# A change to a kernel

A Trainium2 kernel in Tile. Each change is traced through the code before it is run; then its result is given, and at the end why.

## The inputs

From the reference program:

~~~python
D_MODEL = 1024
BATCH = 1
SEQ = 1024
DEPTH = 1
ATT_HEADS = 8
HEAD_DIM = 64
ATT_WIDTH = ATT_HEADS * HEAD_DIM
CONV_GROUPS = 8
CONV_WIDTH = D_MODEL - ATT_WIDTH
CONV_K = 3
FFN_CONV_K = 3
D_FF = 2816
Q_BLOCK = 128
RMS_EPS = 1e-6
IN_COLS = 3 * ATT_WIDTH + 3 * CONV_WIDTH + 2 * D_MODEL
IN_SPLITS = (ATT_WIDTH, 2 * ATT_WIDTH, 3 * ATT_WIDTH,
             3 * ATT_WIDTH + CONV_WIDTH, 3 * ATT_WIDTH + 2 * CONV_WIDTH,
             3 * ATT_WIDTH + 3 * CONV_WIDTH, 3 * ATT_WIDTH + 3 * CONV_WIDTH + D_MODEL)
kernel_name = "hybrid_stickbreak_shortconv_convffn"
_drawn_inputs = setup_inputs
def setup_inputs(seed: int = 0) -> dict:
    key = jax.random.key(seed)
    ks = jax.random.split(key, 14)
    f32 = jnp.float32
    def nrm(k, shape, fan_in):
        return jax.random.normal(k, shape, f32) * (fan_in ** -0.5)
    def gain(k):
        return 1.0 + 0.05 * jax.random.normal(k, (DEPTH, D_MODEL), f32)
    return {
        "x": jax.random.normal(ks[0], (BATCH, SEQ, D_MODEL), f32),
        "norm_mix_pre": gain(ks[1]),
        "w_in": nrm(ks[2], (DEPTH, D_MODEL, IN_COLS), D_MODEL),
        "conv_mix_w": nrm(ks[3], (DEPTH, CONV_K, CONV_WIDTH), CONV_K),
        "w_att_branch": nrm(ks[4], (DEPTH, ATT_WIDTH, D_MODEL), ATT_WIDTH),
        "w_conv_branch": nrm(ks[5], (DEPTH, CONV_WIDTH, D_MODEL), CONV_WIDTH),
        "w_out": nrm(ks[6], (DEPTH, D_MODEL, D_MODEL), D_MODEL),
        "norm_mix_post": gain(ks[7]),
        "norm_ffn_pre": gain(ks[8]),
        "w_up": nrm(ks[9], (DEPTH, D_MODEL, 2 * D_FF), D_MODEL),
        "conv_ffn_w": nrm(ks[10], (DEPTH, FFN_CONV_K, 2 * D_FF), FFN_CONV_K),
        "w_down": nrm(ks[11], (DEPTH, D_FF, D_MODEL), D_FF),
        "norm_ffn_post": gain(ks[12]),
    }
def setup_inputs(seed=0):
    import zlib
    import numpy as np
    out = dict(_drawn_inputs(seed))
    spreads = {}
    factors = {}
    for name, (base, spread) in spreads.items():
        noise = np.random.default_rng([zlib.crc32(name.encode()), seed]).standard_normal(out[name].shape)
        drawn = base * np.exp(spread * noise) if base else spread * noise
        out[name] = __import__('jax').numpy.asarray(drawn.astype(out[name].dtype))
    for name, factor in factors.items():
        out[name] = (out[name] * factor).astype(out[name].dtype)
    return out
~~~

## The kernel

This version passes the check below. Parts that the changes do not touch are left out, as marked.

~~~python
from contextlib import ExitStack
import concourse.bass as bass
import concourse.tile as tile
from concourse import mybir
from concourse.bass import ds
from concourse.masks import make_identity
F16 = mybir.dt.float16
BF16 = mybir.dt.bfloat16
F32 = mybir.dt.float32
I32 = mybir.dt.int32
AF = mybir.ActivationFunctionType
ALU = mybir.AluOpType
AX = mybir.AxisListType
P = 128
T = 1024
D = 1024
KD = D // P
NH = 512
FF = 2816
NFF = FF // P
EPS = 1e-6
GROUPS = (2, 4, 4, 4, 4, 4)
KH = KD // 2
ENGINES = {mybir.EngineType.PE, mybir.EngineType.Activation, mybir.EngineType.DVE, mybir.EngineType.SP}
PASSES = ((0, 0), (0, 1), (1, 0))
class Layer:
    def __init__(self, tc, a):
        self.tc, self.nc, self.a = tc, tc.nc, a
    def slot(self, shape, dt, name):
        return self.slab.tile(shape, dt, tag="s", name=name)
    def small(self, name, w=8, keep=False):
        if keep:
            return self.const.tile([P, w], F32, tag=f"k_{name}", name=name, bufs=1)
        return self.smp.tile([P, w], F32, tag="sm", name=name)
    def junk(self, name):
        return self.junkp.tile([P, D], BF16, tag="junk", name=name)
    def sumsq(self, src, acc, name, w=D):
        self.nc.scalar.activation(self.junk(f"jk_{name}")[:, :w], src, AF.Square, accum_out=acc)
    def scale_of(self, sm, n, keep=False, slack=0):
        return self.scale_pow(*self.scale_mm(*self.scale_sum(sm, n, keep)), slack)
    def scale_sum(self, sm, n, keep=False):
# ... lines 42 to 56 left out
        ps = pool.tile(shape, F32, tag=tag, name=f"pr{self.nsc}")
        self.nc.tensor.matmul(ps[:, 0:1], self.ones, rb, start=True, stop=True)
        return r, ps
    def scale_pow(self, r, ps, slack=0):
# ... lines 61 to 68 left out
    def split(self, dst, src, s, name):
        self.nc.scalar.activation(dst[:, 0, :], src, AF.Copy, scale=s)
        self.nc.vector.scalar_tensor_tensor(dst[:, 1, :], src, s, dst[:, 0, :], ALU.mult, ALU.subtract)
    def mul(self, out, x, y):
        self.nc.vector.tensor_tensor(out, x, y, ALU.mult)
    def wfetch(self, name, srcs, pools=None, after=None):
        nc = self.nc
        ws, wst = (pools or (self.ws, "ws", self.wh, "wh"))[:2]
        sm = self.small(f"sm_{name}", w=8)
        st = []
        for i, src in enumerate(srcs):
# ... lines 80 to 86 left out
    def wsplit(self, name, sm, st, pools=None):
        nc = self.nc
        wh, wht = (pools or (self.ws, "ws", self.wh, "wh"))[2:]
        s, inv = self.scale_of(sm, len(st), keep=len(st) > 1)
        out = []
        for i, t in enumerate(st):
            w = wh.tile([P, 2, D], F16, tag=wht, name=f"wh_{name}_{i}")
            if name[:2] in self.pool_split:
                nc.gpsimd.tensor_scalar(t, t, s, 0.0, ALU.mult, ALU.add)
                nc.scalar.activation(w[:, 0, :], t, AF.Copy)
                nc.gpsimd.tensor_tensor(w[:, 1, :], t, w[:, 0, :], ALU.subtract)
            else:
                self.split(w, t, s, f"{name}_{i}")
            out.append(w)
        return out, inv
# ... lines 102 to 128 left out
    def plan_two(self, steps, names, at, when=None):
        nc = self.nc
        src = [dict(self.wseq)[n][0] for n in names]
# ... lines 132 to 135 left out
            h[i] = self.ws.tile([P, D], F32, tag="ws", name=f"ws_{names[i]}")
# ... lines 137 to 153 left out
        def high(i):
            w = self.wh.tile([P, 2, D], F16, tag="wh", name=f"wh_{names[i]}")
            nc.scalar.activation(w[:, 0, :], h[i], AF.Copy, scale=h["r"][:, 2 + i:3 + i])
            self.wdone[names[i]] = [w], h["r"][:, 4 + i:5 + i]
        def low(i):
            w = self.wdone[names[i]][0][0]
            nc.vector.scalar_tensor_tensor(w[:, 1, :], h[i], h["r"][:, 2 + i:3 + i], w[:, 0, :],
                                           ALU.mult, ALU.subtract)
# ... lines 162 to 165 left out
    def rstd_of(self, src, name):
        nc = self.nc
        sm = self.small(f"r_{name}", w=8)
        self.sumsq(src, sm[:, 0:1], f"n_{name}")
        return self.rstd(sm)
    def rstd(self, sm):
        nc = self.nc
        nc.vector.tensor_scalar(sm[:, 1:2], sm[:, 0:1], 1.0 / D, EPS, ALU.mult, ALU.add)
        nc.gpsimd.tensor_tensor(sm[:, 2:3], sm[:, 1:2], self.neghalf, ALU.pow)
        return sm[:, 2:3]
    def gain_scale(self, g, name, slack=0):
        nc = self.nc
        sm = self.small(f"g_{name}", keep=True)
# ... lines 179 to 185 left out
    def to_hT(self, hT, xn, s, tt, pool, tag, name):
        nc = self.nc
        pt = pool.tile([P, KD, P], F32, tag=tag, name=f"pt_{name}")
        for k in range(KD):
            nc.tensor.transpose(pt[:, k, :], xn[:, ds(k * P, P)], self.ident)
        hi = hT[:, 0, :, ds(tt * P, P)]
        nc.scalar.activation(hi, pt, AF.Copy, scale=s)
# ... lines 193 to 203 left out
    def build(self):
        tc, nc, a = self.tc, self.nc, self.a
        win, wv, wup = a["w_in_nt"], a["w_v"], a["w_up_nt"]
        seq = [("v", [wv[i] for i in range(4)])]
# ... lines 208 to 225 left out
        with ExitStack() as top:
# ... lines 227 to 230 left out
            self.ws = top.enter_context(tc.tile_pool(name="wsp", bufs=4))
            self.wh = top.enter_context(tc.tile_pool(name="whp", bufs=8))
            self.hp = top.enter_context(tc.tile_pool(name="hp", bufs=1))
            self.o16p = top.enter_context(tc.tile_pool(name="o16p", bufs=4))
# ... lines 235 to 237 left out
            self.ident = c.tile([P, P], F32, tag="ident", name="ident")
# ... lines 239 to 245 left out
            self.neghalf = c.tile([P, 1], F32, tag="neghalf", name="neghalf")
# ... lines 247 to 260 left out
    def mixer(self, mid):
        tc, nc, a = self.tc, self.nc, self.a
        hT = self.hp.tile([P, 2, KD, T], F16, tag="hT", name="hT")
        with ExitStack() as ph1:
# ... lines 265 to 271 left out
            pat = pha.enter_context(tc.tile_pool(name="pat", bufs=1, space=bass.MemoryType.PSUM))
            gb = self.slot([P, D], F32, "g_pre")
            xt, xr_, hs, wv = {}, {}, {}, []
# ... lines 275 to 320 left out
            def norm_turn(tt):
                pt = pat.tile([P, 2, NH], F32, tag="z", name=f"pt_pre{tt}", bufs=2)
                pt = pt.rearrange("p two (k t) -> p (two k) t", t=P)
# ... lines 324 to 329 left out
            def keep_busy(n):
                pw = pat.tile([P, NH], F32, tag="o", name="pw", bufs=1)
# ... lines 332 to 339 left out
            for i in range(4):
                rv.append(self.o16p.tile([P, D], F32, tag="o16", name=f"ws_v_{i}"))
# ... lines 342 to 344 left out
            wv += [self.wh.tile([P, 2, D], F16, tag="wh", name=f"wh_v_{i}") for i in range(4)]
# ... lines 346 to 395 left out
            def v_products(tt, q, ks):
                hi, wi = q
# ... lines 398 to 415 left out
            low = norm_turn(1)
# ... lines 417 to 427 left out
            low = norm_turn(2)
# ... lines 429 to 450 left out
            sgn = self.small("sgn", w=32, keep=True)
            smy = self.small("smy", w=16, keep=True)
            ys = {}
# ... lines 454 to 456 left out
            def qk_tile(j, which):
                w, inv = self.wdone[f"{which}{j}"]
# ... lines 459 to 462 left out
                for c in range(2):
# ... lines 464 to 467 left out
                    sl = ds(c * NH, NH)
# ... lines 469 to 478 left out
            def conv_tile(j):
# ... lines 480 to 482 left out
                for n, which in enumerate(("cc", "cx", "cb")):
                    w, inv = self.wdone[f"{which}{j}"]
# ... lines 485 to 493 left out
                    for c in range(2):
                        ps = pm.tile([P, NH], F32, tag="pm", name=f"p{which}{j}_{c}")
                        yield from self.cm_half(w[0], hT, ps, c)
                        sl = ds(c * NH, NH)
# ... lines 498 to 524 left out
                    def f():
                        t = self.slot([P, 2, T], F16, f"p16_{j}")
                        self.split(t, pf[j], h["s"], f"p{j}")
                        acts[0].append(t)
# ... lines 529 to 531 left out
            sig = {}
            def gate0(which, bi):
                w, inv = self.wdone[f"{which}0"]
# ... lines 535 to 541 left out
            def branch(bi, d, pm):
                which = ("wc", "wa")[bi]
                name = f"{which}{d // 2}"
                w, inv = self.wdone[name]
# ... lines 546 to 570 left out
            def scores(u, tt, tl):
                j, i, lo, nm = u["j"], tt, u["lo"], f"{u['nm']}{tl}"
                s = stk[j]
                W = min(NH, (i + 1) * P - lo)
# ... lines 575 to 585 left out
            def scan(t):
# ... lines 587 to 591 left out
                for h in range(2):
                    rev = R[:, h, 0:W][:, ::-1]
                    first = self.edge[:, NH - W:][:, ::-1] if u["top"] else self.zero.broadcast_to([P, W])
# ... lines 595 to 599 left out
            def weigh(t):
                W = t["W"]
# ... lines 602 to 615 left out
            def products(u):
                j, p, lo, NB = u["j"], u["p"], u["lo"], u["nb"]
                c = p // 2
                first = p % 2 == 0 and u["top"]
# ... lines 620 to 636 left out
                if p % 2 == 1 and u["end"]:
# ... lines 638 to 640 left out
                    sl = ds(c * NH, NH)
# ... lines 642 to 654 left out
            first = -56
# ... lines 656 to 677 left out
            lo_, hi_ = ds(0, NH), ds(NH, NH)
# ... lines 679 to 682 left out
            def add(out, x, y):
                nc.vector.tensor_tensor(out, x, y, ALU.add)
            def high(dst, src):
                nc.scalar.activation(dst[:, 0], src, AF.Copy)
            def low(dst, src):
                sub(dst[:, 1], src, dst[:, 0])
# ... lines 689 to 761 left out
        self.xp = self.top.enter_context(tc.tile_pool(name="xp", bufs=4))
        self.h7p = self.top.enter_context(tc.tile_pool(name="h7p", bufs=1))
        self.pz = pm = self.top.enter_context(tc.tile_pool(name="pz", bufs=8, space=bass.MemoryType.PSUM))
        self.sum_psum = (pm, [P, NH], "pm")
        m16 = []
        with ExitStack() as ph2:
            hB = self.h7p.tile([P, 2, 3, KH, NH], F16, tag="hB", name="hB")
            def plan_pair(steps, n, at):
# ... lines 770 to 787 left out
                def part(i, e):
                    ua, ug, s12 = self.praw[n][1:]
                    src = (ua, ug, s12, ua[:, hi_])[i]
                    w = h["w"][i] if i < 3 else h["w"][3][:, :, :NH]
                    if e == 0:
                        nc.scalar.activation(w[:, 0], src, AF.Copy, scale=h["s"])
                    else:
                        nc.vector.scalar_tensor_tensor(w[:, 1], src, h["s"], w[:, 0], ALU.mult, ALU.subtract)
                        if i == 0:
                            sub(ua[:, hi_], ua[:, hi_], s12[:, hi_])
                plan = [(fetch, 0), (lambda: squares(0), 10), (lambda: squares(1), 12), (done, 12), (total, 17),
                        (lambda: self.pair_sums(n), 22), (across, 30), (power, 31)]
                plan += [(lambda i=i, e=e: part(i, e), 32 + 4 * i + 3 * e) for i in range(4) for e in range(2)]
                for f, g in plan:
                    steps.setdefault(at + g, []).append(f)
            def branches(*ds_):
                for d in ds_:
                    for _ in branch(1, d, pm):
                        pass
            def merge_m(d):
                for which, yw in (("gc", "wc"), ("ga", "wa")):
                    y = ys[yw, d]
                    nc.vector.tensor_tensor(y, y, sig[which, d], ALU.mult)
                m = ys["wa", d]
                nc.vector.tensor_tensor(m, m, ys["wc", d], ALU.add)
                return m
            def split_m(d, m):
                t = self.o16p.tile([P, 2, T], F16, tag="o16", name=f"m16_{d}") if d < 4 else \
                    self.slot([P, 2, T], F16, f"m16_{d}")
                self.split(t, m, s_m, f"m{d}")
                m16.append(t)
            self.inv_h = inv_h
            ms = []
            def gated(which, yw):
                y = ys[yw, 0]
                nc.vector.tensor_tensor(y, y, sig[which, 0], ALU.mult)
            def merged():
                add(ys["wa", 0], ys["wa", 0], ys["wc", 0])
                ms.append(ys["wa", 0])
            later = [(branch(0, d, pm), 8) for d in range(4, 8)] + [(branch(1, d, pm), 8) for d in range(6)]
            place(block_halves(0), [n_fill + g for g in (4, 5, 7, 9)])
            place(block_sums(1), [n_fill + g for g in (8, 10, 12, 14, 17)])
            place(block_halves(1), [n_fill + g for g in (14, 16, 19, 21)])
            place(late_blocks(0), [n_fill + g for g in (52, 54, 56, 58, 58, 60, 62, 64, 66)])
            plan_pair(steps, "g1", n_fill + 22)
            steps.setdefault(n_fill + 3, []).append(lambda: gated("gc", "wc"))
            steps.setdefault(n_fill + 45, []).append(lambda: gated("ga", "wa"))
            steps.setdefault(n_fill + 47, []).append(merged)
            with tc.manual_schedule(engines=ENGINES):
                for g, n in later:
                    for _ in range(n):
                        for f in steps.pop(state["done"], ()):
                            f()
                        next(g)
                        state["done"] += 1
                    next(g, None)
            assert not steps, sorted(steps)
            self.pair_fetch("g2")
# ... lines 846 to 852 stand in the diff
                p = gp[d]
                p.prod(1)
                if d > 1:
                    gp[d - 1].prod(4)
                if 1 < d < 7:
                    self.pair_split(f"g{d + 1}")
                    self.pair_fetch(f"g{d + 2}" if d < 6 else "u0")
                if d > 1:
                    ms.append(merge_m(d - 1))
                    if d >= 4:
                        split_m(d - 1, ms[d - 1])
                p.prod(6)
                p.prod(5)
                p.prod(2)
                if d == 1:
                    self.pair_split("g2")
                    self.pair_fetch("g3")
                p.prod(7)
                p.prod(3)
                sig["gc", d], sig["ga", d] = p.ca, p.cg
                self.pair_sums(f"g{d + 2}" if d < 6 else "u0") if d < 7 else None
                if d < 3:
                    branches(5 + d)
                if d == 2:
                    nc.vector.tensor_scalar(smy, smy, 2.0, None, ALU.mult)
                    s_m, inv_m = self.scale_of(smy, 16, keep=True)
                    split_m(0, ms[0])
                    split_m(1, ms[1])
                if d == 3:
                    split_m(2, ms[2])
# ... lines 883 to 987 stand in the diff
            g = max(g for g in range(len(GROUPS)) if self.ff0[g] <= f)
            if self.ff0[g] == f:
                self.dsums[g] = self.small(f"sm_dn{g}", keep=True)
            t = self.slot([P, D], F32, f"ds{f}")
            nc.sync.dma_start(t, self.a["w_down"][f])
            self.sumsq(t, self.dsums[g][:, f - self.ff0[g]:f - self.ff0[g] + 1], f"dn{f}")
        self.dpos += n
    dpos, dsums = 0, {}
    def bank(self, name):
# ... lines 997 to 1012 stand in the diff
        s, inv = self.scale_of(sm, 2, slack=1)
        w = [self.wh.tile([P, 2, D], F16, tag="wh", name=f"wh_{n}_{i}") for i in range(4)]
        self.split(w[0], ua, s, f"{n}_0")
        hi = ds(NH, NH)
        nc.vector.tensor_tensor(ua[:, hi], ua[:, hi], s12[:, hi], ALU.subtract)
        self.split(w[1], ug, s, f"{n}_1")
        self.split(w[2], s12, s, f"{n}_2")
        self.split(w[3][:, :, :NH], ua[:, hi], s, f"{n}_3")
        self.pw[n] = w, inv
    def ffn(self):
        tc, nc, a = self.tc, self.nc, self.a
        ff0 = self.ff0
        f16, invd, yacc, draw = {}, {}, [None] * 8, self.dsums
        ng = len(GROUPS)
        def f_split(g):
            smf, ft = smfs[g], fts[g]
            s, inv = self.scale_of(smf, GROUPS[g], keep=True)
            f16[g] = []
            for n, fo in enumerate(ft):
                t = self.slot([P, 2, T], F16, f"f16_{g}_{n}")
                self.split(t, fo, s, f"f{g}_{n}")
                f16[g].append(t)
            invd[g] = inv
        def dn_split(g, wh=False):
            s, inv = self.scale_of(draw[g], GROUPS[g], keep=True)
            out = []
            for i in range(GROUPS[g]):
                t = self.ws.tile([P, D], F32, tag="ws", name=f"wd2_{g}_{i}")
                nc.sync.dma_start(t, a["w_down"][ff0[g] + i])
                w = self.wh.tile([P, 2, D], F16, tag="wh", name=f"wdh_{g}_{i}") if wh else \
                    self.slot([P, 2, D], F16, f"wdh_{g}_{i}")
                self.split(w, t, s, f"dn{g}_{i}")
                out.append(w)
            draw[g] = out, inv
        def down(g, within=None):
            w, inv = draw.pop(g)
            sm = self.small(f"sd{g}", keep=True)
            self.mul(sm[:, 0:1], invd[g], inv)
            for tt in range(8):
                yacc[tt] = (self.o16p.tile([P, D], F32, tag="o16", name=f"y{g}_{tt}") if tt < 4 else
                            self.xp.tile([P, D], F32, tag="x", name=f"y{g}_{tt}"))
# ... lines 1054 to 1060 left out
                def products(rounds, part):
                    for qs in rounds:
                        for k in range(GROUPS[g]):
                            for hi, wi in qs:
                                for n, (c0, cw) in part:
                                    nc.tensor.matmul(banks[n][:, :cw], f16[g][k][:, hi, ds(tt * P, P)],
                                                     w[k][:, wi, ds(c0, cw)], start=(hi, wi) == (0, 0) and k == 0,
                                                     stop=(hi, wi) == rounds[-1][-1] and k == GROUPS[g] - 1)
                for n in range(len(cols)):
                    banks.append(self.bank(f"pd{g}_{tt}_{n}"))
# ... lines 1071 to 1073 left out
                for n, (c0, cw) in enumerate(cols):
                    ps, sl = banks[n][:, :cw], ds(c0, cw)
# ... lines 1076 to 1085 left out
        def last_down():
            g = ng - 1
            w, inv = draw.pop(g)
# ... lines 1089 to 1092 left out
            x2, o, ss, r = {}, {}, {}, {}
            halves = [(0, NH), (NH, NH)]
# ... lines 1095 to 1097 left out
            def products(tt, qs, banks, begin, end):
                for k in range(GROUPS[g]):
                    for hi, wi in qs:
                        for ps, (c0, cw) in banks:
                            nc.tensor.matmul(ps[:, :cw], f16[g][k][:, hi, ds(tt * P, P)], w[k][:, wi, ds(c0, cw)],
                                             start=begin and (hi, wi) == qs[0] and k == 0,
                                             stop=end and (hi, wi) == qs[-1] and k == GROUPS[g] - 1)
            def summed(tt, n, ps, col):
                sl = ds(*col)
                y = yacc[tt][:, sl]
                nc.vector.scalar_tensor_tensor(y, ps[:, :col[1]], sm[:, 0:1], y, ALU.mult, ALU.add)
                nc.scalar.activation(self.junk(f"jf{tt}_{n}")[:, sl], y, AF.Square, scale=2.0 ** -5,
                                     accum_out=ss[tt][:, n:n + 1])
            def gained(tt, col):
                sl = ds(*col)
                nc.vector.tensor_tensor(o[tt][:, sl], yacc[tt][:, sl], gq[:, sl], ALU.mult)
            def root(tt, n):
                t = ss[tt]
                nc.vector.tensor_scalar(t[:, 4:5], t[:, 0:1], t[:, 1:2], EPS, ALU.add, ALU.add)
                if n > 2:
                    return
                nc.gpsimd.tensor_tensor(t[:, 5:6], t[:, 4:5], self.neghalf, ALU.pow)
                r[tt] = t[:, 5:6]
            def stored(tt, e):
                sl = ds(e * NH, NH)
                nc.vector.scalar_tensor_tensor(o[tt][:, sl], o[tt][:, sl], r[tt], x2[tt][:, sl], ALU.mult, ALU.add)
                nc.sync.dma_start(a["out"][ds(tt * P, P), sl], o[tt][:, sl])
            with tc.manual_schedule(engines=ENGINES):
                load(0)
                for tt in range(8):
# ... lines 1128 to 1164 left out
                    nc.vector.tensor_tensor(t[:, 5:6], t[:, 4:5], t[:, 2:3], ALU.add)
                    nc.gpsimd.tensor_tensor(t[:, 6:7], t[:, 5:6], self.neghalf, ALU.pow)
# ... lines 1167 to 1170 left out
        smfs = [self.small(f"sm_f{g}", keep=True) for g in range(ng)]
        fts = [[] for _ in range(ng)]
        prs = self.pairs
        def finish(f):
            g = max(g for g in range(ng) if ff0[g] <= f)
            fts[g].append(prs[f].finish(smfs[g][:, f - ff0[g]:f - ff0[g] + 1]))
        for g in range(ng):
            for n in range(GROUPS[g]):
# ... lines 1179 to 1181 left out
                if f >= 1 and not begun:
                    if f >= 2:
                        p.prod(1)
                    prs[f - 1].prod(4)
                if f >= 1 and f + 1 < NFF:
                    self.pair_split(f"u{f + 1}")
                if 1 <= f and f + 2 < NFF:
                    self.pair_fetch(f"u{f + 2}")
                if f >= 1 and not begun:
                    finish(f - 1)
                p.prod(6)
                if f >= 2:
                    p.prod(5)
                if f >= 2:
                    p.prod(2)
                p.prod(7)
                if n == 1 and g >= 1:
                    f_split(g - 1)
                    if g < ng - 1:
                        dn_split(g - 1)
                p.prod(3)
                if f == 0:
                    self.pair_sums("u2")
                if n == 1 and 1 <= g < ng - 1:
                    prs[f + 1].prod(1)
                    p.prod(4)
                    finish(f)
                    down(g - 1)
                if f >= 1 and f + 2 < NFF:
                    self.pair_sums(f"u{f + 2}")
                if n == 2:
                    self.dn_sums(GROUPS[g])
        dn_split(ng - 2)
        prs[NFF - 1].prod(4)
        finish(NFF - 1)
        dn_split(ng - 1, True)
        down(ng - 2, lambda: f_split(ng - 1))
        last_down()
class Pair:
# ... lines 1221 to 1233 stand in the diff
        bank = {1: "a", 2: "a", 5: "c", 3: "c"}.get(i, "b")
        first = i in (1, 6, 5)
        if first:
            self.ps[bank] = l.bank(f"p{self.name}{bank}")
        ps = self.ps[bank]
# ... lines 1239 to 1249 stand in the diff
    def evict(self, i, ps):
        l, nc, f = self.l, self.nc, self.name
        lo, hi = ds(0, NH), ds(NH, NH)
        if i == 1:
            self.ca, self.cg = self.out(f"ca{f}"), self.out(f"cg{f}")
            nc.scalar.activation(self.cg[:, lo], ps, AF.Copy)
        elif i == 6:
            nc.vector.tensor_tensor(self.ca[:, hi], ps, self.cg[:, lo], ALU.add)
        elif i == 5:
            self.ug = l.slot([P, T], F32, f"ug{f}")
            nc.scalar.activation(self.ug[:, lo], ps, AF.Copy)
        elif i == 2:
            self.c11(self.ca[:, lo], ps)
        elif i == 7:
            nc.vector.tensor_tensor(self.cg[:, hi], ps, self.cg[:, lo], ALU.add)
            nc.vector.tensor_tensor(self.cg[:, hi], self.cg[:, hi], self.ug[:, lo], ALU.add)
        elif i == 3:
            nc.vector.tensor_tensor(self.ca[:, hi], ps, self.ca[:, hi], ALU.add)
        else:
            nc.vector.tensor_tensor(self.cg[:, lo], ps, self.cg[:, lo], ALU.add)
class Gates(Pair):
    def out(self, name):
        return self.l.xp.tile([P, T], F32, tag="x", name=name)
    def sigmoid(self, dst, src):
        if not hasattr(self, "sc"):
            self.sc = self.l.small(f"sc_{self.name}")[:, 0:1]
            self.l.mul(self.sc, self.l.inv_h, self.inv)
        self.nc.scalar.activation(dst, src, AF.Sigmoid, scale=self.sc)
    def c11(self, dst, ps):
        self.sigmoid(dst, ps)
    def after(self, i):
        lo, hi = ds(0, NH), ds(NH, NH)
        if i in (3, 7, 4):
            t = {3: self.ca[:, hi], 7: self.cg[:, hi], 4: self.cg[:, lo]}[i]
            self.sigmoid(t, t)
class Up(Pair):
    def __init__(self, layer, f):
        super().__init__(layer, f"u{f}")
        self.f = f
    def out(self, name):
        return self.l.slot([P, T], F32, name)
    def c11(self, dst, ps):
        self.nc.scalar.activation(dst, ps, AF.Copy)
    def after(self, i):
        if i == 3:
            self.ua = self.conv(self.l.slot([P, T], F32, f"ua{self.f}"), self.ca, self.f, "a")
    def conv(self, u, c, idx, name):
        l, nc = self.l, self.nc
        sm = l.small(f"cw_{name}{self.f}")
        nc.vector.tensor_scalar(sm[:, 0:3], l.cfw[:, idx, :], self.inv, l.inv_h2, ALU.mult, ALU.mult)
        nc.scalar.activation(u, c, AF.Copy, scale=sm[:, 2:3])
        for lag in (1, 2):
            nc.vector.scalar_tensor_tensor(u[:, lag:], c[:, :T - lag], sm[:, 2 - lag:3 - lag], u[:, lag:],
                                           ALU.mult, ALU.add)
        return u
    def finish(self, acc):
        l, nc = self.l, self.nc
        ug = self.conv(self.ug, self.cg, NFF + self.f, "g")
        nc.scalar.activation(ug, ug, AF.Gelu_apprx_tanh)
        nc.vector.tensor_tensor(self.ua, ug, self.ua, ALU.mult)
        l.sumsq(self.ua, acc, f"f{self.f}")
        return self.ua
# ... lines 1312 to 1326 left out
        "wa": ytiles(np.asarray(w_att_branch)[0]),
        "wc": ytiles(np.asarray(w_conv_branch)[0]),
# ... lines 1329 to 1347 left out
~~~

## The check

Each version is built for the chip and then run in the instruction-level simulator with its race detector on. The run must end, and the outputs must be finite and agree with the reference within bounds. A version can fail by a data race, a semaphore race, a deadlock, NaN or inf, wrong values, a read of memory that it has not written, or a refusal by the build. The simulator fills memory that was never written with NaN and refuses most reads of bytes that still belong to an earlier tile. Tile gives a tile its slot at its first write; tiles of one tag take their slots in the order in which the code first writes them, while other ready work may be reordered; a deadlock over slots is found when the kernel is built.

## Change 1, to the kernel above

~~~diff
--- before.py
+++ after.py
@@ -846,7 +846,11 @@
             for f in late_blocks(1):
                 f()
             self.pair_sums("g2")
-            self.hA, self.hB = hT, hB
+            def block(i, hl, k):
+                if i in (5, 6, 7):
+                    return hB[:, hl, i - 5, k, :]
+                return hT[:, hl, k if i in (1, 4) else KH + k, lo_ if i in (1, 2) else hi_]
+            self.block = block
             gp = {d: Gates(self, f"g{d}") for d in range(1, 8)}
             wo_pools = (self.slab, "s", self.slab, "s")
             for d in range(1, 8):
@@ -883,105 +887,272 @@
                     self.dn_sums(GROUPS[0])
                 if d == 5:
                     wo_raw = self.wfetch("wo", [a["w_out"][k] for k in range(8)], wo_pools, after=ms[4])
+            s_wo, inv_wo = self.scale_of(wo_raw[0], 8, keep=True)
+            wo = []
+            def wo_split(k):
+                w = self.slot([P, 2, D], F16, f"wh_wo_{k}")
+                self.split(w, wo_raw[1][k], s_wo, f"wo_{k}")
+                wo.append(w)
+            wo_split(0)
+            wo_split(1)
+            self.pair_scale("u0")
             gp[7].prod(4)
-            wo, inv_wo = self.wsplit("wo", *wo_raw, wo_pools)
-            ms.append(merge_m(7))
-            split_m(7, ms[7])
             self.mul(sgn[:, 24:25], inv_m, inv_wo)
-        self.hA = hA = self.hp.tile([P, 2, KD, T], F16, tag="hT", name="hA")
-        self.hB = hB = self.h7p.tile([P, 2, 3, KH, NH], F16, tag="hB", name="hB2")
+            nc.vector.tensor_scalar(sgn[:, 25:26], sgn[:, 24:25], 2.0 ** -5, None, ALU.mult)
+        hA = self.hp.tile([P, 2, 2, KH, T], F16, tag="hT", name="hA")
+        hB = self.h7p.tile([P, 3, 2, KH, NH], F16, tag="hB", name="hB2")
+        def block(i, hl, k):
+            if i in (5, 6, 7):
+                return hB[:, i - 5, hl, k, :]
+            return hA[:, int(i in (2, 3)), hl, k, lo_ if i in (1, 2) else hi_]
+        self.block = block
         dram = self.top.enter_context(tc.tile_pool(name="dram", bufs=1, space=bass.MemoryType.DRAM))
         self.x2 = [dram.tile([P, D], F32, tag=f"x2_{tt}", name=f"x2d_{tt}") for tt in range(8)]
         self.yd = [dram.tile([P, D], F32, tag=f"yd_{tt}", name=f"yd_{tt}") for tt in range(8)]
-        gp = self.xp.tile([P, D], F32, tag="x", name="g_post")
-        nc.gpsimd.dma_start(gp, a["g_mix_post"].broadcast_to([P, D]))
+        gp_ = self.xp.tile([P, D], F32, tag="x", name="g_post")
+        nc.gpsimd.dma_start(gp_, a["g_mix_post"].broadcast_to([P, D]))
         gf = self.xp.tile([P, D], F32, tag="x", name="g_ffn")
         nc.gpsimd.dma_start(gf, a["g_ffn_pre"].broadcast_to([P, D]))
         s_h2, self.inv_h2 = self.gain_scale(gf, "ffn", 2)
-        def out_proj(tt):
-            xt = xr.pop(tt)
-            sm = self.small(f"r_post{tt}")
-            h = self.slot([P, D], F32, f"hn{tt}")
-            jk = self.junk(f"jk_n_post{tt}")
-            for nh in range(2):
-                ps = self.bank(f"py{tt}_{nh}")
-                sl = ds(nh * NH, NH)
-                for k in range(8):
-                    for p, (hi, wi) in enumerate(PASSES):
-                        nc.tensor.matmul(ps, m16[k][:, hi, ds(tt * P, P)], wo[k][:, wi, sl],
-                                         start=k == 0 and p == 0, stop=k == 7 and p == 2)
-                nc.scalar.activation(jk[:, sl], ps, AF.Square, scale=sgn[:, 24:25], accum_out=sm[:, 3 + nh:4 + nh])
-                nc.vector.scalar_tensor_tensor(h[:, sl], ps, sgn[:, 24:25], gp[:, sl], ALU.mult, ALU.mult)
-            nc.vector.tensor_tensor(sm[:, 0:1], sm[:, 3:4], sm[:, 4:5], ALU.add)
-            r = self.rstd(sm)
-            y = self.xp.tile([P, D], F32, tag="x", name=f"x2_{tt}")
-            nc.vector.scalar_tensor_tensor(y, h, r, xt, ALU.mult, ALU.add)
-            nc.sync.dma_start(self.x2[tt], y)
-            r2 = self.rstd_of(y, f"ffn{tt}")
-            nc.vector.scalar_tensor_tensor(h, y, r2, gf, ALU.mult, ALU.mult)
-            return h
-        def blocks(tt, h):
-            pt = [self.bank(f"pt{tt}_{e}") for e in range(2)]
-            for k in range(KD):
-                nc.tensor.transpose(pt[k // KH][:, ds((k % KH) * P, P)], h[:, ds(k * P, P)], self.ident)
-            sl = ds((tt % 4) * P, P)
-            p3 = [p.rearrange("p (k t) -> p k t", k=KH) for p in pt]
-            s2 = ds(NH + (tt % 4) * P, P)
-            b11, b21, b22, t4 = hA[:, :, :KH, sl], hA[:, :, KH:, sl], hA[:, :, KH:, s2], hA[:, :, :KH, s2]
-            t1, t2, t3 = [hB[:, :, e, :, sl] for e in range(3)]
-            if tt < 4:
-                for p, b in zip(p3, (b11, b21)):
-                    nc.scalar.activation(b[:, 0], p, AF.Copy, scale=s_h2)
-                    nc.vector.scalar_tensor_tensor(b[:, 1], p, s_h2, b[:, 0], ALU.mult, ALU.subtract)
-                return
-            tb = [self.slot([P, 2, KH, P], F32, f"tb{tt}_{e}") for e in range(2)]
-            def halves(dst, src):
-                nc.scalar.activation(dst[:, 0], src, AF.Copy)
-                nc.vector.tensor_tensor(dst[:, 1], src, dst[:, 0], ALU.subtract)
-            nc.vector.scalar_tensor_tensor(tb[0][:, 0], p3[0], s_h2, b11[:, 0], ALU.mult, ALU.subtract)
-            nc.vector.tensor_tensor(tb[0][:, 0], tb[0][:, 0], b11[:, 1], ALU.subtract)
-            halves(t1, tb[0][:, 0])
-            nc.vector.scalar_tensor_tensor(tb[0][:, 1], p3[1], s_h2, tb[0][:, 0], ALU.mult, ALU.subtract)
-            halves(t2, tb[0][:, 1])
-            hb = self.slot([P, 2, KH, P], F32, f"hb{tt}")
-            for e in range(2):
-                nc.scalar.activation(hb[:, e], p3[e], AF.Copy, scale=s_h2)
-            nc.vector.tensor_tensor(tb[1][:, 0], hb[:, 1], hb[:, 0], ALU.subtract)
-            nc.vector.tensor_tensor(tb[1][:, 1], b21[:, 0], tb[0][:, 1], ALU.subtract)
-            nc.vector.tensor_tensor(tb[1][:, 1], tb[1][:, 1], b21[:, 1], ALU.add)
-            halves(b22, hb[:, 1])
-            halves(t3, tb[1][:, 0])
-            halves(t4, tb[1][:, 1])
-        xr = {}
+        nc.vector.tensor_scalar(gf, gf, s_h2, None, ALU.mult)
+        self.pairs = {f: Up(self, f) for f in range(NFF)}
+        p0, p1 = self.pairs[0], self.pairs[1]
+        seq = (0, 4, 1, 5, 2, 6, 3, 7)
+        xr, h, sq, ps, y = {}, {}, {}, {}, {}
+        todo = []
+        def drain(n):
+            for f in todo[:n]:
+                f()
+            del todo[:n]
         def load_xr(tt):
             xr[tt] = self.ws.tile([P, D], F32, tag="ws", name=f"xr{tt}")
             nc.sync.dma_start(xr[tt], a["x"][ds(tt * P, P), :])
+        def begin(tt):
+            sq[tt] = self.small(f"r_post{tt}")
+            ps[tt] = [self.bank(f"py{tt}_{nh}") for nh in range(2)]
+        def products(tt, nh, ks):
+            for k in ks:
+                for p, (hi, wi) in enumerate(PASSES):
+                    nc.tensor.matmul(ps[tt][nh], m16[k][:, hi, ds(tt * P, P)], wo[k][:, wi, ds(nh * NH, NH)],
+                                     start=k == 0 and p == 0, stop=k == 7 and p == 2)
+        def taken(tt, nh):
+            if nh == 0:
+                h[tt] = self.slot([P, D], F32, f"hn{tt}")
+            sl = ds(nh * NH, NH)
+            nc.scalar.activation(self.junk(f"jk_n_post{tt}_{nh}")[:, sl], ps[tt][nh], AF.Square, scale=sgn[:, 25:26],
+                                 accum_out=sq[tt][:, nh:nh + 1])
+            nc.vector.scalar_tensor_tensor(h[tt][:, sl], ps[tt][nh], sgn[:, 24:25], gp_[:, sl], ALU.mult, ALU.mult)
+        def root(tt, second):
+            t = sq[tt]
+            if second:
+                nc.vector.tensor_scalar(t[:, 5:6], t[:, 4:5], EPS, None, ALU.add)
+                nc.gpsimd.tensor_tensor(t[:, 6:7], t[:, 5:6], self.neghalf, ALU.pow)
+            else:
+                nc.vector.tensor_scalar(t[:, 2:3], t[:, 0:1], t[:, 1:2], EPS, ALU.add, ALU.add)
+                nc.gpsimd.tensor_tensor(t[:, 3:4], t[:, 2:3], self.neghalf, ALU.pow)
+        def resid(tt):
+            y[tt] = self.xp.tile([P, D], F32, tag="x", name=f"x2_{tt}")
+            nc.vector.scalar_tensor_tensor(y[tt], h[tt], sq[tt][:, 3:4], xr[tt], ALU.mult, ALU.add)
+            nc.sync.dma_start(self.x2[tt], y[tt])
+        def squared(tt):
+            nc.scalar.activation(self.junk(f"jk_n_ffn{tt}"), y[tt], AF.Square, scale=2.0 ** -5,
+                                 accum_out=sq[tt][:, 4:5])
+        def normed(tt):
+            nc.vector.scalar_tensor_tensor(h[tt], y[tt], sq[tt][:, 6:7], gf, ALU.mult, ALU.mult)
+        def sub_(out, x, y):
+            nc.vector.tensor_tensor(out, x, y, ALU.subtract)
         hs = {}
-        load_xr(0)
-        for tt in range(8):
-            if tt + 1 < 8:
-                load_xr(tt + 1)
-            hs[tt] = out_proj(tt)
-            if tt == 0:
-                self.pair_split("u0")
-                self.pair_fetch("u1")
-            if tt == 3:
-                self.pair_sums("u1")
-                self.pair_split("u1")
-            if tt == 4:
-                self.pair_fetch("u2")
-            for t in {2: (0,), 3: (1,), 4: (2,), 5: (3, 4), 6: (5,), 7: (6,)}.get(tt, ()):
-                blocks(t, hs[t])
-        self.pairs = {f: Up(self, f) for f in range(NFF)}
-        p0, p1 = self.pairs[0], self.pairs[1]
-        p0.prod(1)
-        p1.prod(1)
-        p0.prod(2)
-        with tc.high_priority():
-            blocks(7, hs[7])
-        p1.prod(2)
-        p0.prod(5)
-        p1.prod(5)
+        def light_high(tt):
+            hs[tt] = self.wh.tile([P, 2, D], F16, tag="wh", name=f"hs{tt}").rearrange("p a (l c) -> p a l c", l=2)
+            nc.scalar.activation(hs[tt][:, :, 0], h[tt].rearrange("p (a c) -> p a c", a=2), AF.Copy)
+        def light_low(tt):
+            sub_(hs[tt][:, :, 1], h[tt].rearrange("p (a c) -> p a c", a=2), hs[tt][:, :, 0])
+            nc.sync.dma_start_transpose(hA.rearrange("p a l k t -> p (a l k) t")[:, :, ds(tt * P, P)],
+                                        hs[tt].rearrange("p a l c -> p (a l c)"))
+        def heavy(tt):
+            A, B = h[tt], h[tt - 4]
+            st = {}
+            dst = [hB[:, e].rearrange("p l k t -> p (l k) t")[:, :, ds((tt - 4) * P, P)] for e in range(3)]
+            dst += [hA[:, e].rearrange("p l k t -> p (l k) t")[:, :, ds(tt * P, P)] for e in range(2)]
+            def half(n):
+                if n == 4:
+                    return st["c"].rearrange("p c -> p c").bitcast(F16)[:, ds(D, D)]
+                t = "a" if n < 2 else "b"
+                if t not in st:
+                    st[t] = self.wh.tile([P, 2, D], F16, tag="wh", name=f"hs{tt}{t}")
+                return st[t][:, n % 2]
+            def high(n, src):
+                nc.scalar.activation(half(n)[:, :NH], src, AF.Copy)
+            def low(n, src):
+                sub_(half(n)[:, NH:], src, half(n)[:, :NH])
+                nc.sync.dma_start_transpose(dst[n], half(n))
+            def first():
+                sub_(B[:, lo_], A[:, lo_], B[:, lo_])
+                high(0, B[:, lo_])
+            def second():
+                st["c"] = self.wh.tile([P, D], F32, tag="wh", name=f"hs{tt}c")
+                sub_(st["c"][:, lo_], A[:, hi_], B[:, lo_])
+                high(1, st["c"][:, lo_])
+                high(4, A[:, hi_])
+            def third():
+                sub_(A[:, lo_], A[:, hi_], A[:, lo_])
+                high(2, A[:, lo_])
+            def fourth():
+                sub_(B[:, hi_], B[:, hi_], st["c"][:, lo_])
+                high(3, B[:, hi_])
+            todo.extend([first, second, lambda: low(0, B[:, lo_]), third, lambda: low(1, st["c"][:, lo_]), fourth,
+                         lambda: low(4, A[:, hi_]), lambda: low(2, A[:, lo_]), lambda: low(3, B[:, hi_])])
+        pt = {}
+        def turned(tt):
+            pt[tt] = [self.bank(f"pt{tt}_{e}") for e in range(2)]
+            for k in range(KD):
+                nc.tensor.transpose(pt[tt][k // KH][:, ds((k % KH) * P, P)], h[tt][:, ds(k * P, P)], self.ident)
+        def k_t(p):
+            return p.rearrange("p (k t) -> p k t", k=KH)
+        with tc.manual_schedule(engines=ENGINES):
+            load_xr(0)
+            load_xr(4)
+            yc, ya = ys["wc", 7], ys["wa", 7]
+            self.mul(yc, yc, sig["gc", 7])
+            wo_split(2)
+            wo_split(3)
+            self.mul(ya, ya, sig["ga", 7])
+            wo_split(4)
+            add(ya, ya, yc)
+            m7 = self.slot([P, 2, T], F16, "m16_7")
+            m16.append(m7)
+            nc.scalar.activation(m7[:, 0], ya, AF.Copy, scale=s_m)
+            wo_split(5)
+            nc.vector.scalar_tensor_tensor(m7[:, 1], ya, s_m, m7[:, 0], ALU.mult, ALU.subtract)
+            wo_split(6)
+            wo_split(7)
+            self.pair_first("u0")
+            for i in (2, 1, 3):
+                self.pair_part("u0", i)
+            begin(0), begin(4)
+            for k in range(8):
+                for tt in (0, 4):
+                    for nh in range(2):
+                        products(tt, nh, [k])
+            load_xr(1)
+            begin(1)
+            products(1, 0, range(8))
+            for tt in (0, 4):
+                taken(tt, 0), taken(tt, 1)
+                root(tt, False)
+            resid(0), squared(0)
+            resid(4), squared(4)
+            root(0, True)
+            taken(1, 0)
+            normed(0)
+            root(4, True)
+            light_high(0)
+            normed(4)
+            light_low(0)
+            products(1, 1, range(8))
+            heavy(4)
+            drain(1)
+            for m in range(3, 8):
+                t, prev = seq[m], seq[m - 1]
+                begin(t)
+                if m == 6:
+                    self.pair_scale("u1")
+                products(t, 0, range(8))
+                if m < 7:
+                    products(t, 1, range(8))
+                    load_xr(t)
+                if m == 5:
+                    self.pair_fetch("u1")
+                taken(prev, 1)
+                root(prev, False)
+                drain(1)
+                resid(prev), squared(prev)
+                if m == 7:
+                    load_xr(7)
+                drain(2)
+                root(prev, True)
+                if m == 6:
+                    self.pair_first("u1")
+                drain(1)
+                taken(t, 0)
+                normed(prev)
+                if prev == 3:
+                    drain(2)
+                elif prev < 4:
+                    light_high(prev)
+                    drain(2)
+                    light_low(prev)
+                    drain(1)
+                else:
+                    if m == 6:
+                        self.pair_sums("u1", self.ws.tile([P, D], F32, tag="ws", name="s12_u1"))
+                    heavy(prev)
+                    drain(3)
+            products(7, 1, range(5))
+            turned(3)
+            products(7, 1, range(5, 8))
+            p0.mm(1)
+            s3, s7 = ds(3 * P, P), ds(NH + 3 * P, P)
+            def b_high(e):
+                nc.scalar.activation(hA[:, e, 0, :, s3], k_t(pt[3][e]), AF.Copy)
+            def b_low(e):
+                sub_(hA[:, e, 1, :, s3], k_t(pt[3][e]), hA[:, e, 0, :, s3])
+            b_high(0)
+            taken(7, 1)
+            b_low(0)
+            root(7, False)
+            b_high(1)
+            hq = self.slot([P, 2, KH, P], F32, "hq")
+            nc.scalar.activation(hq[:, 0], k_t(pt[3][0]), AF.Copy)
+            b_low(1)
+            drain(2)
+            resid(7)
+            p0.take(1)
+            squared(7)
+            self.pair_part("u1", 2)
+            root(7, True)
+            p1.mm(1)
+            p1.take(1)
+            normed(7)
+            p0.mm(2)
+            p0.take(2)
+            turned(7)
+            p1.mm(2)
+            q0, q1 = pt[7]
+            tb = [self.slot([P, 2, KH, P], F32, f"tb{e}") for e in range(2)]
+            def halves(e, src, dst):
+                return (lambda: nc.scalar.activation(dst[:, 0], src, AF.Copy),
+                        lambda: sub_(dst[:, 1], src, dst[:, 0]))
+            t1, t2, t3, t4 = tb[0][:, 0], tb[0][:, 1], tb[1][:, 0], tb[1][:, 1]
+            h1, l1 = halves(0, t1, hB[:, 0, :, :, s3])
+            h2, l2 = halves(1, t2, hB[:, 1, :, :, s3])
+            h3, l3 = halves(2, t3, hB[:, 2, :, :, s3])
+            h4, l4 = halves(3, t4, hA[:, 0, :, :, s7])
+            h5, l5 = halves(4, hq[:, 1], hA[:, 1, :, :, s7])
+            sub_(t1, k_t(q0), hq[:, 0])
+            h1()
+            sub_(t2, k_t(q1), t1)
+            l1()
+            h2()
+            nc.scalar.activation(hq[:, 1], k_t(q1), AF.Copy)
+            p1.take(2)
+            p0.mm(5)
+            l2()
+            sub_(t3, hq[:, 1], k_t(q0))
+            h3()
+            h5()
+            sub_(t4, k_t(pt[3][1]), t2)
+            l3()
+            h4()
+            l5()
+            l4()
+            p0.take(5)
+            p1.mm(5)
+            p1.take(5)
+            drain(len(todo))
+        self.pair_part("u1", 1)
+        self.pair_part("u1", 3)
+        self.pair_fetch("u2")
     def dn_sums(self, n):
         nc = self.nc
         for f in range(self.dpos, min(NFF, self.dpos + n)):
@@ -997,16 +1168,36 @@
         return self.pz.tile([P, NH], F32, tag="pm", name=name)
     def pair_fetch(self, n):
         self.praw[n] = self.wfetch(n, self.psrc[n])
-    def pair_sums(self, n):
+    def pair_sums(self, n, s12=None):
         nc = self.nc
         sm, (ua, ug) = self.praw[n]
-        s12 = self.slot([P, D], F32, f"s12_{n}")
+        s12 = s12 or self.slot([P, D], F32, f"s12_{n}")
         lo, hi = ds(0, NH), ds(NH, NH)
         nc.vector.tensor_tensor(s12[:, lo], ug[:, lo], ug[:, hi], ALU.add)
         nc.vector.tensor_tensor(s12[:, hi], s12[:, lo], ua[:, lo], ALU.subtract)
         nc.vector.tensor_tensor(ug[:, lo], ua[:, lo], ug[:, lo], ALU.subtract)
         self.praw[n] = sm, ua, ug, s12
     praw, pw = {}, {}
+    def pair_scale(self, n):
+        s, inv = self.scale_of(self.praw[n][0], 2, slack=1)
+        self.pscale[n] = s
+        self.pw[n] = [None] * 4, inv
+    def pair_first(self, n):
+        w = self.pw[n][0]
+        w[0] = self.wh.tile([P, 2, D], F16, tag="wh", name=f"wh_{n}_0")
+        raw = self.praw[n][1]
+        self.split(w[0], raw[0] if isinstance(raw, list) else raw, self.pscale[n], f"{n}_0")
+    def pair_part(self, n, i):
+        w = self.pw[n][0]
+        w[i] = self.wh.tile([P, 2, D], F16, tag="wh", name=f"wh_{n}_{i}")
+        if i < 3:
+            self.split(w[i], self.praw[n][1 + i], self.pscale[n], f"{n}_{i}")
+            return
+        hi = ds(NH, NH)
+        sm, ua, ug, s12 = self.praw[n]
+        self.nc.vector.tensor_tensor(ua[:, hi], ua[:, hi], s12[:, hi], ALU.subtract)
+        self.split(w[3][:, :, :NH], ua[:, hi], self.pscale[n], f"{n}_3")
+    pscale = {}
     def pair_split(self, n):
         nc = self.nc
         sm, ua, ug, s12 = self.praw.pop(n)
@@ -1221,13 +1412,10 @@
     A = {1: (0, 0), 2: (0, 1), 3: (3, 0), 4: (1, 1), 5: (2, 0), 6: (2, 1), 7: (1, 0)}
     def __init__(self, layer, name):
         self.l, self.name, self.nc, self.ps = layer, name, layer.nc, {}
-    def block(self, i, hl, k):
-        hA, hB = self.l.hA, self.l.hB
-        lo, hi = ds(0, NH), ds(NH, NH)
-        if i in (5, 6, 7):
-            return hB[:, hl, i - 5, k, :]
-        return {1: hA[:, hl, k, lo], 2: hA[:, hl, KH + k, lo], 3: hA[:, hl, KH + k, hi], 4: hA[:, hl, k, hi]}[i]
     def prod(self, i):
+        self.mm(i)
+        self.take(i)
+    def mm(self, i):
         l, nc = self.l, self.nc
         w, self.inv = l.pw[self.name]
         wt, wc = self.A[i]
@@ -1239,11 +1427,13 @@
         n = 0
         for k in range(KH):
             for wi, hi in PASSES:
-                nc.tensor.matmul(ps, w[wt][:, wi, ds(wc * NH + k * P, P)], self.block(i, hi, k),
+                nc.tensor.matmul(ps, w[wt][:, wi, ds(wc * NH + k * P, P)], l.block(i, hi, k),
                                  start=first and n == 0, stop=n == 3 * KH - 1, skip_group_check=True)
                 n += 1
-        with l.tc.high_priority():
-            self.evict(i, ps)
+    def take(self, i):
+        bank = {1: "a", 2: "a", 5: "c", 3: "c"}.get(i, "b")
+        with self.l.tc.high_priority():
+            self.evict(i, self.ps[bank])
         self.after(i)
     def after(self, i):
         pass
~~~

### Trace

1. Hunks in order.
 - Hunk 1: `self.hA, self.hB` become a closure `block(i, hl, k)` over `hT`, `hB`.
 - Hunk 2a: `wo` is scaled and split piecewise (slab tag "s"), `pair_scale("u0")` is added, and `sgn[:, 25:26]` is added.
 - Hunk 2b: `hA` becomes `[P, 2, 2, KH, T]` (tag "hT") and `hB` becomes `[P, 3, 2, KH, NH]` (tag "hB"), with a new `block`.
 - Hunk 2c: `gf` is scaled by `s_h2`. The out projection, norms and block building are rewritten into one manual schedule, using tags "wh" (8), "ws" (4), "x" (4), "pm" (8 banks), "s", "sm", and DMA transposes on `nc.sync`.
 - Hunk 3: `pair_sums` takes an `s12`; `pair_scale`, `pair_first` and `pair_part` are new.
 - Hunks 4 and 5: `Pair.block` goes away and `prod` becomes `mm` plus `take`.

2. Hunk 1: for i=1 the old block was `hA[:, hl, k, lo]` and the new one takes index k for i in (1, 4), lo for i in (1, 2). i=2 gives KH+k, lo; i=3 gives KH+k, hi; i=4 gives k, hi. All four match, as does `hB[:, hl, i - 5, k, :]`. Closed.

3. New layouts: 2·2·4·1024·2 = 32768 bytes against 2·8·1024·2 = 32768 for `hA`; `hB` is 3·2·4·512·2 = 24576, unchanged. i in (2, 3) takes a=1, i in (1, 4) takes a=0. Both tags keep their size.

4. Light path, tt=0: `hs[0]` is `[P, a, l, c]` with a the feature half and l high or low. Flattened, 2048 columns make 16 blocks of 128, ordered (a l k), and the destination `"p a l k t -> p (a l k) t"` sliced at tt·128 has the same order. F16 is 2 bytes, the partition dimension is 128, the destination is SBUF and the issuer is SP. The Trainium skill's DMA page asks for just that, and warns about two transposing streams. Every transpose here is on `nc.sync`, one stream. Closed.

5. Heavy path, tt=4, A=h4, B=h0. `first` makes B_lo = A_lo − B_lo (old t1). `second` makes c_lo = A_hi − t1 (t2) and stores A_hi's high part (b22). `third` makes A_hi − A_lo (t3). `fourth` makes B_hi − t2 (t4). Destinations are hB 0, 1, 2, hA[0], hA[1]; old t4 was block 4 and b22 block 3, so they agree. `half(4)` is the F16 view of c, elements 1024 to 2047, that is F32 columns 512 to 1023, disjoint from c_lo. Does B change before its light copy? `light_low(0)` is issued before `heavy(4)`. Closed.

6. Norm arithmetic: (x·inv/32)² = (x·inv)²/1024, so `accum_out` sums are mean squares, and EPS is added afterwards. `squared` uses the same 2^-5. This agrees with `1.0 / D`.

7. Tag "wh", 8 slots. u0 takes 4 after g6 and g7 finish. hs0, a4, c4, b4 fill 8. At m=3 `light_high(1)` needs hs0's slot, whose transpose is already issued. m=4: a5, c5 use slots whose transposes come earlier. m=5: b5, hs2. m=6: u1's w0, a6, c6; m=7: b6, total 4+1+3 = 8. Afterwards `pair_part("u1", 2)` takes a6's. No cycle.

8. Tag "ws", 4 slots: xr0, xr4 beside u0's two raws; xr1 follows the u0 parts. At m=5: xr2, xr6 and u1's ua, ug. At m=6: xr3 takes xr2's, whose `resid(2)` came in m=5, and s12_u1 takes xr6's after `resid(6)`. xr7 comes after `resid(3)`. Closed.

9. PSUM: four banks for tt 0 and 4, then two for 1. Late: ps(7,1), pt3 ×2, p0 "a", p1 "a", pt7 ×2 is 7, and ps(7,1) is read by `taken(7, 1)` before `turned(7)`. `mm(2)` stays in bank "a". At most 8. Tag "x": ca7, cg7, `gp_`, `gf`, then y0 after the two gate multiplications. Closed. The slab's bufs and the "sm" bufs are in left-out lines, so no sum is formed there.

10. `pair_first("u1")` runs at m=6 before `pair_sums`, while `praw` holds `[ua, ug]`; `isinstance(raw, list)` picks ua, which `pair_sums` does not alter. `pair_part` indices 1 → ug, 2 → s12 are right, and 3 subtracts s12_hi from ua_hi after w0. Closed.

11. Who writes every column that the first products read? `p0.mm(1)` issues, for k in 0..3, matmuls whose moving operand is `l.block(1, hi, k)` = `hA[:, 0, hi, k, lo_]`, tokens 0 to 511. Writers of hA[:, 0] in that range:
 - `light_low(0)`: tokens 0–127.
 - `light_low(1)` at m=3: 128–255.
 - `light_low(2)` at m=5: 256–383.
 - tt=3 at m=7: the branch `if prev == 3: drain(2)` runs no light path. `heavy(6)` writes hA at tokens 768–895, not here.

12. Tokens 384–511 (`s3 = ds(3 * P, P)`) are therefore written only by `b_high(0)`, `nc.scalar.activation(hA[:, e, 0, :, s3], ...)`, and `b_low(0)`. Where do they stand? The order is `turned(3)`, `products(7, 1, range(5, 8))`, `p0.mm(1)`, the definitions, `b_high(0)`, `taken(7, 1)`, `b_low(0)`. Both writes come after the matmuls that need them.

13. Could `mm` defer its instructions? It loops at once over k and `PASSES` and calls `nc.tensor.matmul`; only `take` carries the eviction. Could Tile turn the order round? Its dependencies follow the order of the code, so the later `b_high(0)` becomes a write after the read and waits for it. The matmul runs first on every schedule.

14. What lies in those bytes? `hA` is a new tile in the single "hT" slot, whose earlier owner was `hT`. Columns 384–511 of hA[:, 0] have had no write under the new tile, so the read meets bytes of the earlier tile. The simulator refuses that before any value is compared.

15. Other first products: `p1.mm(1)` comes after both `b_low`s; `p0.mm(2)` reads hA[:, 1] lo after `b_high(1)` and `b_low(1)`. `p0.mm(5)` reads hB[0] with tokens `s3` from `h1()` and `l1()`, both issued before it; `p1.mm(5)` likewise. Only `p0.mm(1)` is early.

16. Weighing: the layout, the block algebra and the visible slot counts close. The one certain fault is `p0.mm(1)` reading token columns 384–511 of `hA` before `b_high(0)` and `b_low(0)` write them. It is met on every schedule. A slab deadlock remains only as an unseen possibility. The forecast is a refused read of bytes this tile has not written.

Verdict before the run: it reads memory that it has not written, or goes out of bounds (chance of passing: 4 in 100).

### Result

The version read memory that it had not written, or went out of bounds.

~~~text
RuntimeError: Attempt to read data for sbuf tensor hA_5289 (id: 576) accessed memory that's potentially conflicting with
  - hT_105 (line 263, 
~~~

## Trying a fix

Steps 11 to 14 found this fault. The refused reader of `hA_5289` (id 576) is `p0.mm(1)`; `hT_105`, allocated at line 263, is the earlier owner of the same slot. The message is cut after that line number. The call must follow `b_low(0)`, which completes tokens 384 to 511.

~~~diff
--- before.py
+++ after.py
@@ -1092,5 +1092,4 @@
             turned(3)
             products(7, 1, range(5, 8))
-            p0.mm(1)
             s3, s7 = ds(3 * P, P), ds(NH + 3 * P, P)
             def b_high(e):
@@ -1101,4 +1100,5 @@
             taken(7, 1)
             b_low(0)
+            p0.mm(1)
             root(7, False)
             b_high(1)
~~~

Both halves of `hA[:, 0]` at `s3` are now written before `p0.mm(1)` reads them, and `p0.take(1)` still follows. The tag "pm" keeps its order of first writes: `pt[3]`, p0's bank, p1's bank, `pt[7]`. No tile is added, so a new deadlock is unlikely. The other products find their columns written. What remains is values that the refused read hid, chiefly the layout of the transposing DMAs. Chance of passing: 82 in 100.

The patched version passed the check.

The run confirms the repair: the patched version passed, though it was not run on a chip. It also bears out that the layout of the transposing DMAs, the forecast's open risk, hid no second fault. The patch cures the fault and adds no more order than the data needs. The matmuls of `p0.mm(1)` now wait for `b_high(0)` and `b_low(0)`, as their operand requires; no other printed place needs mending.

## Why change 1 failed

Dependencies follow the order of the code, so a matmul's read of its operand does not wait for writes that stand after it. By the check's own rule, most reads of bytes that still belong to an earlier tile are refused, and this matmul's was. Before the change, `p0.prod(1)` stood after `blocks(3, hs[3])`, which wrote both halves of token tile 3.

On a chip (not run) the matmuls would multiply `hT` data for 128 tokens of the first up-projection block and give wrong sums, by the code's order.

The trace in hindsight. The forecast was right, with the right cause. Steps 11 and 12 decided it, by listing the writers of `hA[:, 0]` per token tile; step 14 named the earlier owner, which the message confirms. The "ws" and "wh" counts, the five heavy destinations and the byte sizes recount as stated. Step 9 left the slab and "sm" counts open because their pools are left out; the patched version, which differs only in where `p0.mm(1)` stands, settles that they build. Step 13 leaned on the dependencies following the code's order, which the result agrees with.

To carry over. When a product, or a write that it reads, is moved and the operand tile is built by several paths, list the writer of every column range it reads and check that each stands earlier in the code, above all the one tile handled outside the loop's usual path.
